# A change to a kernel

A Trainium2 kernel in raw Bass. Each change is traced through the code before it is run; then its result is given, and at the end why.

## The inputs

From the reference program:

~~~python
D_MODEL = 1024
BATCH = 1
SEQ = 1024
DEPTH = 1
CTX_LEN = 256
GRID_W = 64
CHUNK = 128
RET_HEADS = 4
RET_QK_DIM = 128
RET_V_DIM = 128
RET_WIDTH = RET_HEADS * RET_V_DIM
GMLP_GROUPS = 4
GMLP_GROUP_DIM = 128
GMLP_WIDTH = GMLP_GROUPS * GMLP_GROUP_DIM
MIX_WIDTH = RET_WIDTH + GMLP_WIDTH
IN_COLS = 4 * RET_WIDTH + 2 * GMLP_WIDTH
D_FF = 2816
N_MOD = 9
ROPE_BASE = 10000.0
EPS = 1e-6
kernel_name = "hybrid_retention_gmlp_macaron_dit"
_drawn_inputs = setup_inputs
def setup_inputs(seed: int = 0) -> dict:
    key = jax.random.key(seed)
    ks = jax.random.split(key, 20)
    f32 = jnp.float32
    nrm = lambda k, s, sc: jax.random.normal(k, s, f32) * sc
    base_rate = np.log(-np.log(1.0 - 2.0 ** (-5.0 - np.arange(RET_HEADS)))).astype(np.float32)
    ret_decay = jnp.asarray(base_rate)[None, None, :] + nrm(ks[12], (DEPTH, 2, RET_HEADS), 0.05)
    return {
        "x": nrm(ks[0], (BATCH, SEQ, D_MODEL), 1.0),
        "c": nrm(ks[1], (BATCH, D_MODEL), 1.0),
        "ctx": nrm(ks[2], (BATCH, CTX_LEN, D_MODEL), 1.0),
        "c_ctx": nrm(ks[3], (D_MODEL,), 1.0),
        "w_ada": nrm(ks[4], (DEPTH, D_MODEL, N_MOD * D_MODEL), 0.02),
        "b_ada": nrm(ks[5], (DEPTH, N_MOD * D_MODEL), 0.02),
        "norm_g": 1.0 + nrm(ks[6], (DEPTH, 3, D_MODEL), 0.02),
        "ffn1_w1": nrm(ks[7], (DEPTH, D_MODEL, 2 * D_FF), D_MODEL ** -0.5),
        "ffn1_w2": nrm(ks[8], (DEPTH, D_FF, D_MODEL), D_FF ** -0.5),
        "w_in": nrm(ks[9], (DEPTH, D_MODEL, IN_COLS), D_MODEL ** -0.5),
        "ret_decay": ret_decay,
        "gmlp_ws": nrm(ks[10], (DEPTH, GMLP_GROUPS, CHUNK, CHUNK), 0.5 * CHUNK ** -0.5),
        "gmlp_bs": 1.0 + nrm(ks[11], (DEPTH, GMLP_GROUPS, CHUNK), 0.02),
        "w_out": nrm(ks[13], (DEPTH, MIX_WIDTH, D_MODEL), MIX_WIDTH ** -0.5),
        "ffn2_w1": nrm(ks[14], (DEPTH, D_MODEL, 2 * D_FF), D_MODEL ** -0.5),
        "ffn2_w2": nrm(ks[15], (DEPTH, D_FF, D_MODEL), D_FF ** -0.5),
        "final_g": 1.0 + nrm(ks[16], (D_MODEL,), 0.02),
    }
def setup_inputs(seed=0):
    import zlib
    import numpy as np
    out = dict(_drawn_inputs(seed))
    spreads = {}
    factors = {}
    for name, (base, spread) in spreads.items():
        noise = np.random.default_rng([zlib.crc32(name.encode()), seed]).standard_normal(out[name].shape)
        drawn = base * np.exp(spread * noise) if base else spread * noise
        out[name] = __import__('jax').numpy.asarray(drawn.astype(out[name].dtype))
    for name, factor in factors.items():
        out[name] = (out[name] * factor).astype(out[name].dtype)
    return out
~~~

## The kernel

This version passes the check below. Parts that the changes do not touch are left out, as marked.

~~~python
from contextlib import ExitStack
import numpy as np
import concourse.bass as bass
from concourse import mybir
ALU = mybir.AluOpType
ACT = mybir.ActivationFunctionType
F32 = mybir.dt.float32
F32R = mybir.dt.float32r
P = 128
D = 1024
KT = D // P
SEQ, CTX = 1024, 256
FF = 2816
NF = FF // P
HEADS, GROUPS = 4, 4
CHUNK = 128
NCH = SEQ // CHUNK
NMOD = 9
TB = 512
EPS = 1e-6
K_SCALE = float(P) ** -0.5
GRID_W = 64
UC = 256
N_ADA = NMOD * D // UC
ADA_FIRST = 12
NIT = NF // 2
U_FFN1 = 0
U_MIX = U_FFN1 + 4 * NIT
WIN = {"q": 0, "k": 2, "v": 4, "g": 6, "u": 8, "vg": 10}
MIX_UNITS = ([("ctx", "ck", 0), ("ctx", "ck", 1), ("ctx", "cv", 0), ("ctx", "cv", 1)]
             + [("lat", a, p) for p in range(2) for a in ("k", "q", "v")]
             + [("lat", a, p) for a in ("g", "vg", "u") for p in range(2)]
             + [("out", tb, p) for tb in range(2) for p in range(4)])
MIX_ADA = 12
U_FFN2 = U_MIX + len(MIX_UNITS) + 2
C_ABS, C_LOW, C_UP, C_XIF, C_XIB, C_END = 0, 128, 256, 384, 512, 640
Z_LAT, Z_CTX, Z_CHUNK, Z_END = (0, 1), ((2, 3), (4, 5)), 6, 8
BLOCKS = [(1, 0, CTX), (0, 0, TB), (0, TB, TB)]
DVE_SQUARES = 4
DVE_UNIT = 23
NRING = 6
NM = 7
# ... lines 43 to 49 stand in the diff
        if kind == "ctx":
            fills.append((i, a, p, 0))
        elif kind == "out":
            fills += [(i, "out", a, 2 * p + t) for t in range(2)]
        elif a in ("v", "vg"):
            fills += [(i, a, p, j) for j in range(4)]
            if a == "v":
                if p == 0:
                    fills += [(i, "state0", d, 0) for d in range(2)]
                h = 2 * p
                head = lambda h, *names: [(i, name, h, j) for name in names for j in range(2)]
                fills += head(h, "kt", "score", "uf", "ub", "o") + head(h + 1, "kt", "score")
                fills += [(i, "ysum", h, 0)] + head(h + 1, "uf", "ub") + head(h, "yscale") + head(h + 1, "o")
                late = [[(i + 1, "ysum", h + 1, 0)], [(i + 1, "yscale", h + 1, j) for j in range(2)]]
        else:
            for n in range(4):
                t, tb = (n % 2, n // 2) if (a, p) in (("k", 0), ("u", 1)) else (n // 2, n % 2)
                fills.append((i, a, 2 * p + t, tb))
                if a == "u":
                    fills.append((i, "mixed", 2 * p + t, tb))
                if late:
                    fills += late.pop(0)
    return fills
FILLS = mixer_fills()
FILL = {(name, a, b): n for n, (_, name, a, b) in enumerate(FILLS)}
LAST_FILL = [max(n for n, f in enumerate(FILLS) if f[0] == i and f[1] in (a, kind)) for i, (kind, a, _) in enumerate(MIX_UNITS)]
FIRST_FILL = [min(n for n, f in enumerate(FILLS) if f[0] == i) for i in range(len(MIX_UNITS))]
def layer(nc, x, ctx, c2, ada_units, w_units, w2_units, b_ada, norm_g, final_g, decay, ws, bs, cosine, sine, consts, powers, ident, out):
    stack = ExitStack()
    with stack:
        def at(name, shape, dt, offset):
            return nc.alloc_sbuf_tensor_at(name, shape, dt, offset=offset)
        top = [192]
        def keep(name, shape, dt):
            n = 4 * int(np.prod(shape[1:]))
            n += -n % 32
            top[0] += n
            return at(name, shape, dt, top[0] - n)
        X = keep("X", [P, KT, SEQ], F32)
        HH = keep("HH", [P, KT, SEQ], F32R)
        HL = keep("HL", [P, KT, SEQ], F32R)
# ... lines 91 to 109 left out
        R = top[0]
# ... lines 111 to 170 left out
        WVH = at("WVH", [P, NM, 4, P], F32R, R + 49152)
        WVL = at("WVL", [P, NM, 4, P], F32R, R + 63488)
# ... lines 173 to 177 left out
        RAW1 = at("RAW1", [P, KT, UC], F32, R + 32768)
        LAST = [(WVH[:, 3, :, :], WVL[:, 3, :, :]), (WVH[:, 2, :, :], WVL[:, 2, :, :])]
# ... lines 180 to 243 left out
        s_wraw = sem("block_unit_loaded")
        s_raw1 = sem("second_block_unit_loaded")
        s_wsum = sem("weight_sums_ready")
        s_wh = sem("weight_block_high_done")
        s_wl = sem("weight_block_low_done")
        s_m = [sem(f"product{m}_ready") for m in range(NM)]
# ... lines 250 to 265 left out
        s_v = [sem(f"token_sum{v}_ready") for v in range(4)]
        s_vh = [sem(f"token_sum{v}_high_done") for v in range(4)]
        s_vl = [sem(f"token_sum{v}_low_done") for v in range(4)]
# ... lines 269 to 279 left out
                return s_ym, a + 1
            if name == "mixed":
                return s_mx, sum(f[1] == "mixed" for f in FILLS[:n + 1])
            return s_free[n % NRING], sum(FILLS[m][1] not in ("uf", "ub", "ysum", "mixed")
                                          for m in range(n % NRING, n + 1, NRING))
        def scale_bank(place, b):
            return {(0, 2): ST_BANK, (1, 0): PS[2], (1, 2): ST_BANK, (2, 2): PS[4], (3, 2): PS[0]}.get((place, b), RB_BANK)
        def last_release(bank):
            return release(max(n for n in range(len(FILLS)) if n % NRING == bank))
        NORMS = [(0, b) for b in range(3)] + [(1, b) for b in range(3)] + [(2, 1), (2, 2), (3, 1), (3, 2)]
        J = {key: j for j, key in enumerate(NORMS)}
        FFN = [dict(T=3, blocks=BLOCKS, step=0, y=0, v=0, unit=U_FFN1, per=4)]
        y_all = [24 * NIT + 2]
        def mods_done(a):
            return a if a <= ADA_FIRST else ADA_FIRST + (a - ADA_FIRST) // 2
        def highs(u):
            if u >= U_MIX:
                return u - 2 * NIT - (2 if u >= U_MIX + MIX_ADA else 0)
            return 2 * (u // 4) + u % 4
        def mix_unit(i):
            return U_MIX + i + (2 if i >= MIX_ADA else 0)
        def steps(f):
            return [(ft, t) for ft in range(2) for t in range(f["T"])]
        def first_bank(a):
            return a % 4
        def down_bank(s, d):
            return (4, 5, 0, 1)[d % 4] if s else 4 + d % 2
        def tokens(t, b):
            _, t0, n = BLOCKS[b]
            return lambda k: t[:, k, t0:t0 + n]
        def modulated_tile(place, b, k):
            if place == 2:
                return ((B11, B21) if b == 1 else (B12, B22))[k // 4][:, k % 4, :]
            return NB[place][3][k % 4][:, 0:BLOCKS[b][2]]
        def weight_block(m, raw=None):
            raw = WR[:, 0] if raw is None else raw
            gate, up = slice(0, P), slice(P, 2 * P)
            return (raw[:, 0:4, up], raw[:, 4:8, up], ST[:, 1], raw[:, 0:4, gate], ST[:, 0],
                    raw[:, 4:8, gate], ST[:, 2])[m]
        def direct_block(n):
            return weight_block((0, 1, 3, 5)[n])
# ... lines 321 to 326 stand in the diff
            high = (HH[:, k, first], HH[:, 4 + k, first], V2H[:, k, :], HH[:, k, second], V3H[:, k, :],
                    V4H[:, k, :], HH[:, 4 + k, second])[m]
            low = (HL[:, k, first], HL[:, 4 + k, first], V2L[:, k, :], HL[:, k, second], V3L[:, k, :],
                   V4L[:, k, :], HL[:, 4 + k, second])[m]
            return high, low
        def token_sum(v):
            return (B11, B22, B12, B21)[v]
        def product_bank(m, q):
            return PS[((A0, A1)[q], B_, (A0, A1)[q], D_, (A0, A1)[q], (A0, A1)[q], D_)[m]]
        def y_bank(n):
            return PS[2 + n % NYB]
        def streams(b):
            return (XC, HCH, HCL) if b == 0 else (X, HH, HL)
        block = stack.enter_context(nc.Block())
        @block.sync
        def _(sp):
            sp.dma_start(CIN[:, :, :], c2).then_inc(s_c, 16)
            def unit(u, slot):
                sp.dma_start(WR[:, slot], w_units[u]).then_inc(s_raw[slot], 16)
            def first_ada(a):
                if a >= 3:
                    sp.wait_ge(s_ada, a - 2)
                sp.dma_start(WS[:, a % 3], ada_units[a]).then_inc(s_first[a % 3], 16)
            def tokens_in(b):
                _, t0, n = BLOCKS[b]
                dst, src = (XC, ctx) if b == 0 else (X, x)
                sp.dma_start(dst[:, :, t0:t0 + n],
                             src.rearrange("(k p) t -> p k t", p=P)[:, :, t0:t0 + n]).then_inc(s_x[b], 16)
            first_ada(0)
            for dst, src in ((LG[:, :], decay), (IDX[:, :], powers), (BA[:, :, :], b_ada),
                             (NG[:, :, :], norm_g), (FG[:, :], final_g), (ID[:, :], ident)):
                sp.dma_start(dst, src).then_inc(s_const, 16)
            tokens_in(0)
            for a in range(1, ADA_FIRST):
                first_ada(a)
                if a in (2, 4):
                    tokens_in(a // 2)
                if a in (7, 9):
                    unit(U_FFN1 + (a - 7) // 2, (a - 7) // 2)
            def ffn(f, it, w2r, prefetch):
                for j in range(2):
# ... lines 368 to 392 left out
            sp.dma_start(RAW1[:, :, :], w_units[U_FFN2 + 1]).then_inc(s_raw1, 16)
# ... lines 394 to 397 left out
            sp.wait_ge(s_wl, 4)
# ... lines 399 to 401 left out
            with sp.Fori(2, NF - 1) as g:
                sp.wait_ge(s_dl, g)
                down_unit(g)
                sp.wait_ge(s_wl, weights_done(g, 5))
# ... lines 406 to 415 left out
        def _(pool):
            pool.memset(NEGH[:, :], -0.5).then_inc(s_w2lo, 1)
            def low(u):
                unit_low(u % 2, highs(u) + 1)
            def unit_low(slot, count):
                pool.wait_ge(s_hi, count)
                pool.tensor_tensor(WL[:, slot], WR[:, slot], WH[:, slot].bitcast(F32),
                                   ALU.subtract).then_inc(s_lo[slot], 1)
# ... lines 424 to 430 left out
            def norm_low(place, b, first=0, last=KT):
                _, hh, hl = streams(b)
                j = J[place, b]
                for k in range(first, last):
                    pool.wait_ge(s_hh, 8 * j + k + 1)
                    pool.tensor_tensor(tokens(hl, b)(k), modulated_tile(place, b, k), tokens(hh, b)(k).bitcast(F32),
                                       ALU.subtract).then_inc(s_hl, 1)
# ... lines 438 to 442 left out
            low(U_FFN1)
            norm_low(0, 1)
            norm_low(0, 2)
            low(U_FFN1 + 1)
            def ffn(f, it, w2r, w2h, w2l, prefetch):
                for j in range(2):
                    pool.wait_ge(s_w2hi, f["v"] + 2 * it + j + 1)
                    pool.tensor_tensor(w2l[:, j], w2r[:, :], w2h[:, j].bitcast(F32),
                                       ALU.subtract).then_inc(s_w2lo, 1)
# ... lines 452 to 475 left out
                    pool.wait_ge(s_fill, FILL["score", h, 1] + 1)
                    pool.wait_ge(s_q, 2 * h + 1)
                    dst = q
                pool.tensor_tensor(dst, q, XI[:, 4 * d + h, :].unsqueeze(1).to_broadcast([P, NCH, P]),
                                   ALU.mult).then_inc(s_q, 1)
            def cat_low(n):
                k, t0 = n % 8, n // 8 * TB
                pool.wait_ge(s_cath, n + 1)
                src = RET[:, k, t0:t0 + TB] if k < 4 else GM[:, k - 4, t0:t0 + TB]
                pool.tensor_tensor(HL[:, k, t0:t0 + TB], src, HH[:, k, t0:t0 + TB].bitcast(F32),
                                   ALU.subtract).then_inc(s_catl[0], 1)
            low(U_MIX + 5)
            pool.wait_ge(s_exp, 17)
            for n, (i, name, a, b) in enumerate(FILLS):
                if n == FIRST_FILL[i] and 5 <= i < len(MIX_UNITS) - 1 and i + 1 != DVE_UNIT:
                    low(mix_unit(i + 1))
                if (name, b) == ("kt", 0):
                    decay_queries(a, 0)
                if (name, b) == ("score", 1) and a % 2 == 0:
                    decay_queries(a, 1)
                if name == "ysum":
                    power(RS[:, 8:16], MS[:, 8:16], s_ym, a + 1, s_yr)
                    if a % 2 == 0:
                        decay_queries(a + 1, 1)
                if (name, b) == ("vg", 3):
                    power(RS[:, 16:32], MS[:, 16:32], s_lv, a + 1, s_lr)
                if (name, a, b) == ("mixed", GROUPS - 1, 0):
                    for m in range(0, 8, 2):
                        cat_low(m)
                if (name, a, b) == ("out", 0, 1):
                    for m in range(8, 16, 2):
                        cat_low(m)
                if (name, a, b) == ("out", 1, 1):
                    norm_rsqrt(2, 1)
                if (name, a, b) in (("out", 1, 2), ("out", 1, 3)):
                    norm_low(2, 1, 4 * (b - 2), 4 * (b - 1))
            def low_part(slot, src, count):
                pool.wait_ge(s_wh, count)
                pool.tensor_tensor(WVL[:, slot], src, WVH[:, slot].bitcast(F32), ALU.subtract).then_inc(s_wl, 1)
            def weight_low(g, m, raw=None):
                low_part(weight_slot(g, m), weight_block(m, raw), weights_done(g, m))
# ... lines 517 to 522 stand in the diff
                    weight_low(g + 1, m)
# ... lines 524 to 537 stand in the diff
            with pool.Fori(0, NF // 2 - 2) as it:
                for q in range(2):
                    block_period(2 * it + 2 + q)
            block_period(NF - 2)
            weight_low(NF - 1, 6)
            pool.wait_ge(s_dh, NF)
            pool.tensor_tensor(WVL[:, 0:2, :, :], W2R[:, :].rearrange("p (a k c) -> p a k c", a=2, k=4),
                               WVH[:, 0:2, :, :].bitcast(F32), ALU.subtract).then_inc(s_dl, 1)
            for k in range(1, 4):
                pool.wait_ge(s_sqt[0], k + 1)
                if k > 1:
                    pool.wait_ge(s_qt[0], k - 1)
                pool.tensor_tensor(SQT[:, 0, :], SQT[:, 0, :], SQT[:, k, :], ALU.add).then_inc(s_qt[0], 1)
            for b in (1, 2):
                norm_rsqrt(3, b)
        @block.scalar
        def _(act):
            def high(slot, raw_count):
                act.wait_ge(s_raw[slot], raw_count)
                act.activation(WH[:, slot], WR[:, slot], ACT.Copy).then_inc(s_hi, 1)
            def mix_high(i):
                if i >= 2:
                    act.wait_ge(s_fill, LAST_FILL[i - 2] + 1)
                u = mix_unit(i)
                high(u % 2, 16 * (u // 2 + 1))
            def square(place, b, k):
                n, (xs, _, _) = BLOCKS[b][2], streams(b)
                j = J[place, b]
                if 8 * j + k >= 2:
                    act.wait_ge(s_acc, 8 * j + k - 1)
                act.activation(NB[place][0][:, k % 2, 0:n], tokens(xs, b)(k), ACT.Square).then_inc(s_sq, 1)
            def norm_high(place, b, first=0, last=KT):
                _, hh, _ = streams(b)
                j = J[place, b]
                for k in range(first, last):
                    act.wait_ge(s_hf, 8 * j + k + 1)
                    act.activation(tokens(hh, b)(k), modulated_tile(place, b, k), ACT.Copy).then_inc(s_hh, 1)
            act.wait_ge(s_c, 16)
            act.activation(CS[:, :, :], CIN[:, :, :], ACT.Silu).then_inc(s_cs, 1)
            for b in range(3):
                act.wait_ge(s_x[b], 16)
                for k in range(KT):
                    square(0, b, k)
            act.wait_ge(s_const, 16 * 6)
            act.activation(LG[:, :], LG[:, :], ACT.Exp).then_inc(s_exp, 1)
            act.wait_ge(s_lg, 1)
            for dh in range(8):
                act.activation(Z[:, dh, :], IDX[:, :], ACT.Exp, scale=LG[:, dh:dh + 1]).then_inc(s_exp, 1)
            for b in range(3):
                norm_high(0, b)
                if b != 1:
                    high(b // 2, 16)
            def off(f, t):
                s, t0, _ = f["blocks"][t]
                return SEQ if s else t0
            def ffn(f, it, ph, w2r, w2h, prefetch, last=False):
                nsteps = 2 * f["T"]
                order = steps(f)
                for i, (ft, t) in enumerate(order):
                    n = f["step"] + nsteps * it + i
                    nt = f["blocks"][t][2]
                    act.wait_ge(s_gu, n + 1)
                    act.activation(SG[:, i % 2, 0:nt], PS[2 * (i % 2)][:, 0:nt], ACT.Silu).then_inc(s_silu, 1)
                    act.wait_ge(s_prod, n + 3)
                    act.activation(ph[:, ft, off(f, t):off(f, t) + nt], PR[:, i % 2, 0:nt],
                                   ACT.Copy).then_inc(s_ph, 1)
                    if i < 2:
                        if i == 0:
                            act.wait_ge(s_yd, f["y"] + 8 * f["T"] * it + 2)
                        act.wait_ge(s_w2raw, 16 * (f["v"] + i + 1) + 32 * it)
                        act.activation(w2h[:, i], w2r[:, :], ACT.Copy).then_inc(s_w2hi, 1)
                    if (ft, t) == (0, f["T"] - 1) and prefetch:
                        high(0, 8 * (f["unit"] + f["per"]) + 16 + 8 * f["per"] * it)
                if prefetch and not last:
                    high(1, 8 * (f["unit"] + f["per"]) + 16 + 8 * f["per"] * it)
            def down_squares(f, place, t):
                for k in range(KT):
                    act.wait_ge(s_yd, f["y"] + 8 * f["T"] * (NIT - 1) + 8 * t + k + 3)
                    square(place, t + 3 - f["T"], k)
            def high_part(slot, src):
                act.activation(WVH[:, slot], src, ACT.Copy).then_inc(s_wh, 1)
            def weight_high(g, m, raw=None):
                if m in (2, 3, 4, 6):
                    act.wait_ge(s_wsum, 4 * g - 4 + {4: 1, 3: 2, 2: 3, 6: 4}[m])
                high_part(weight_slot(g, m), weight_block(m, raw))
            def next_high(g, m):
                if isinstance(g, int) and g == 2:
                    act.wait_ge(s_m[SLOT1.index(m)], g)
                else:
                    act.wait_ge(s_m[m], g)
                act.wait_ge(s_wraw, 16 * g)
                weight_high(g, m)
            def first_copy(g, q):
                act.wait_ge(s_m[0], g + 1)
                act.activation(PU[:, q, :], product_bank(0, q)[:, :], ACT.Copy).then_inc(s_p1, 1)
            def second_copy(g, q):
                act.wait_ge(s_m[2], g + 1)
                act.activation(U2[:, :], product_bank(2, q)[:, :], ACT.Copy).then_inc(s_u2, 1)
            def third_copy(g, q):
                act.wait_ge(s_m[4], g + 1)
                act.activation(U3[:, :], product_bank(4, q)[:, :], ACT.Copy).then_inc(s_u3, 1)
            def gated_high(g, q, t):
                act.wait_ge(s_fp[t], g + 1)
                src = UP2[:, :] if t else PU[:, q, :]
                act.activation(PXH[:, t * TB:(t + 1) * TB], src, ACT.Copy).then_inc(s_fh[t], 1)
            def token_high(v, k):
                act.wait_ge(s_v[v], k + 1)
                act.activation(token_block((3, 2, 4, 5)[v], k)[0], token_sum(v)[:, k, :], ACT.Copy).then_inc(s_vh[v], 1)
            def silu_second(src):
                act.activation(G2[:, :], src, ACT.Silu).then_inc(s_g2, 1)
            def silu_first(src):
                act.activation(SG1[:, :], src, ACT.Silu).then_inc(s_g1, 1)
            def down_high(g):
                act.wait_ge(s_dr, 16 * g + 16)
                act.activation(W2H[:, :], W2R[:, :], ACT.Copy).then_inc(s_dh, 1)
            def block_period(g, q):
                next_high(g, 6)
                gated_high(g - 1, 1 - q, 1)
                act.wait_ge(s_fl[0], g - 1)
                first_copy(g, q)
                next_high(g + 1, 0)
                next_high(g + 1, 1)
                act.wait_ge(s_c12, g - 1)
                second_copy(g, q)
                next_high(g + 1, 2)
                next_high(g + 1, 3)
                act.wait_ge(s_c22, g - 1)
                third_copy(g, q)
                next_high(g + 1, 4)
                act.wait_ge(s_c22, g)
                silu_second(G2[:, :])
                act.wait_ge(s_m[5], g + 1)
                act.wait_ge(s_fp[0], g)
                silu_first(product_bank(5, q)[:, :])
                next_high(g + 1, 5)
# ... lines 673 to 675 left out
            def last_period(g, q):
                next_high(g, 6)
# ... lines 678 to 684 left out
                act.wait_ge(s_m[1], g + 1)
                act.wait_ge(s_dr, 16 * g + 16)
                act.activation(WVH[:, 0:2, :, :], W2R[:, :].rearrange("p (a k c) -> p a k c", a=2, k=4),
# ... lines 688 to 690 left out
                act.wait_ge(s_m[5], g + 1)
# ... lines 692 to 702 left out
            high(1, 16 * ((U_MIX + 1) // 2 + 1))
# ... lines 704 to 724 left out
            for n, (i, name, a, b) in enumerate(FILLS):
# ... lines 726 to 728 left out
                if name in ("cv", "state0", "v", "vg", "kt", "o", "g", "u"):
                    act.wait_ge(s_fill, n + 1)
                if name == "cv":
                    act.activation(VC[:, :, a * UC:(a + 1) * UC], ps[:, :].rearrange("p (b c) -> p b c", b=2),
                                   ACT.Copy).then_inc(free, 1)
                elif name == "state0":
                    act.activation(S0[:, a, :, :], ps[:, :].rearrange("p (h v) -> p h v", h=HEADS),
                                   ACT.Copy).then_inc(free, 1)
                elif name in ("v", "vg"):
                    dst = V2 if (name, a) == ("vg", 1) else V
                    act.activation(dst[:, 2 * b:2 * b + 2, :], ps[:, :].rearrange("p (b c) -> p b c", b=2),
                                   ACT.Copy if name == "v" else ACT.Gelu_apprx_tanh).then_inc(free, 1)
                elif name == "kt":
                    for d in range(2):
                        act.activation(KZ[d][:, 4 * b:4 * b + 4, :], ps[:, :].rearrange("p (c d) -> p c d", c=4),
                                       ACT.Copy, scale=Z[:, 4 * d + a, Z_LAT[d]:Z_LAT[d] + 1]).then_inc(free if d else s_kz, 1)
                elif name == "o":
                    act.activation(RET[:, a, b * TB:(b + 1) * TB], ps[:, :], ACT.Copy).then_inc(s_oc, 1)
                    act.activation(KF[:, a % 2, b * TB:(b + 1) * TB], ps[:, :], ACT.Square).then_inc(free, 1)
                elif name in ("g", "u"):
                    if n_gate >= 2:
                        act.wait_ge(s_cat, n_gate - 1)
                    act.activation(GU[:, n_gate % 2, :], ps[:, :],
                                   ACT.Silu if name == "g" else ACT.Gelu_apprx_tanh).then_inc(free, 1)
                    n_gate += 1
                if (name, a, b) in (("mixed", GROUPS - 1, 0), ("out", 0, 1)):
                    act.wait_ge(s_fill, FILL["mixed", GROUPS - 1, b])
                    act.wait_ge(s_cat, 14 + 2 * b)
                    t0 = b * TB
                    for k in range(KT):
                        src = RET[:, k, t0:t0 + TB] if k < 4 else GM[:, k - 4, t0:t0 + TB]
                        act.activation(HH[:, k, t0:t0 + TB], src, ACT.Copy).then_inc(s_cath, 1)
                if name == "out" and n > FILL["out", 0, 0]:
                    m = n - FILL["out", 0, 0] - 1
                    act.wait_ge(*release(n - 1))
                    square(2, 1 + m // 8, m % 8)
                if (name, a, b) in (("out", 1, 2), ("out", 1, 3)):
                    norm_high(2, 1, 4 * (b - 2), 4 * (b - 1))
                if (name, a, b) == ("out", 1, 4):
                    act.wait_ge(s_wraw, 16)
                    for n, slot in enumerate(DIRECT):
# ... lines 770 to 776 stand in the diff
            def second_modulated(k):
                j, h = J[2, 2], modulated_tile(2, 2, k)
                act.wait_ge(s_xm, 8 * j + k + 1)
                act.activation(h, h, ACT.Identity, scale=GAIN[:, 2, k, 0:1], bias=MODS[:, 6 * KT + k, 0:1]).then_inc(s_hf, 1)
            down_high(0)
            act.activation(U2[:, 0:1], ID[:, 0:1], ACT.Silu)
            for k in range(4):
                second_modulated(k)
                norm_high(2, 2, k, k + 1)
            act.wait_ge(s_m[5], 1)
            silu_first(PS[B_][:, :])
            for k in range(4, KT):
                second_modulated(k)
# ... lines 790 to 800 stand in the diff
            weight_high(1, 4, RAW1)
# ... lines 802 to 808 stand in the diff
                token_high(2, k)
            gated_high(0, 0, 1)
            second_copy(1, 1)
            act.wait_ge(s_wl, weights_done(1, 5))
            for k in range(4):
                token_high(3, k)
# ... lines 815 to 833 stand in the diff
            block_period(NF - 2, 0)
            last_period(NF - 1, 1)
            act.wait_ge(s_m[6], NF)
            for t in range(2):
                for k in range(KT):
                    act.wait_ge(s_fyd, NYB + 16 * (NF - 1) + 8 * t + k + 1)
                    act.activation(SQT[:, 8 * t + k, :], X[:, k, t * TB:(t + 1) * TB], ACT.Square).then_inc(s_sqt[t], 1)
        @block.vector
        def _(dve):
            chain = [0]
            def link(ins):
                chain[0] += 1
                ins.then_inc(s_chain, 1)
                dve.wait_ge(s_chain, chain[0])
            link(dve.memset(ONES[:, :], 1.0))
            dve.memset(MS[:, :], 0.0).then_inc(s_prod, 2)
            dve.memset(RS[:, :], 0.0).then_inc(s_pl, 2)
            dve.memset(AS[:, 0, 0, :], 0.0).then_inc(s_yd, 2)
            dve.memset(GATE[:, 2], 0.0).then_inc(s_fyd, NYB)
            def add_square(place, b, k):
                n, j = BLOCKS[b][2], J[place, b]
                sq, acc = NB[place][0], NB[place][1]
                dve.wait_ge(s_sq, 8 * j + k + 1)
                if k == 0:
                    if j:
                        dve.wait_ge(s_st, j)
                    ins = dve.tensor_copy(acc[:, 0:n], sq[:, 0, 0:n])
                else:
                    dve.wait_ge(s_acc, 8 * j + k)
                    ins = dve.tensor_tensor(acc[:, 0:n], acc[:, 0:n], sq[:, k % 2, 0:n], ALU.add)
                ins.then_inc(s_acc, 1)
            def add_squares(place, b):
                for k in range(KT):
                    add_square(place, b, k)
            def norm_mean(place, b):
                nb, j = BLOCKS[b][2] // P, J[place, b]
                dve.wait_ge(s_st, j + 1)
                dve.tensor_scalar(MS[:, 0:nb], ST_BANK[:, 0:nb], 1.0 / D, EPS, ALU.mult, ALU.add).then_inc(s_ms, 1)
            def diagonal(nb, rs, dst):
                return dve.tensor_tensor(dst, ID[:, :].unsqueeze(1).to_broadcast([P, nb, P]),
                                         rs.unsqueeze(2).to_broadcast([P, nb, P]), ALU.mult)
# ... lines 875 to 981 left out
            def ffn(f, it, ph, pl, last=False):
                nsteps = 2 * f["T"]
                def low_part(n, i, ft, o, nt):
                    dve.wait_ge(s_ph, n + 1)
                    dve.tensor_tensor(pl[:, ft, o:o + nt], PR[:, i % 2, 0:nt], ph[:, ft, o:o + nt].bitcast(F32),
                                      ALU.subtract).then_inc(s_pl, 1)
# ... lines 988 to 1045 left out
            def unit_low(u):
                dve.wait_ge(s_hi, highs(u) + 1)
                dve.tensor_tensor(WL[:, u % 2], WR[:, u % 2], WH[:, u % 2].bitcast(F32),
                                  ALU.subtract).then_inc(s_lo[u % 2], 1)
# ... lines 1050 to 1081 left out
            def cat_low(b):
                cols = slice(b * TB, (b + 1) * TB)
                for k in range(1, KT, 2):
                    dve.wait_ge(s_cath, 8 * b + k + 1)
                    src = RET[:, k, cols] if k < 4 else GM[:, k - 4, cols]
                    dve.tensor_tensor(HL[:, k, cols], src, HH[:, k, cols].bitcast(F32),
                                      ALU.subtract).then_inc(s_catl[1], 1)
            def weight_sums(g, raw=None):
                a11, a12, a22 = weight_block(0, raw), weight_block(1, raw), weight_block(5, raw)
                s1, s2, s3, s4 = weight_block(3, raw), ST[:, 1], ST[:, 0], ST[:, 2]
                dve.tensor_tensor(s3, a11, s1, ALU.subtract).then_inc(s_wsum, 1)
                dve.wait_ge(s_wsum, 4 * g - 3)
                dve.tensor_tensor(s1, s1, a22, ALU.add).then_inc(s_wsum, 1)
                dve.wait_ge(s_wsum, 4 * g - 2)
                dve.tensor_tensor(s2, s1, a11, ALU.subtract).then_inc(s_wsum, 1)
                dve.wait_ge(s_wsum, 4 * g - 1)
                dve.tensor_tensor(s4, a12, s2, ALU.subtract).then_inc(s_wsum, 1)
            def next_sums(g):
                dve.wait_ge(s_wl, weights_done(g - 1, NM - 1))
# ... lines 1101 to 1103 left out
            for n, (i, name, a, b) in enumerate(FILLS):
# ... lines 1105 to 1163 left out
                elif name == "vg":
# ... lines 1165 to 1173 left out
                    if b == 3:
                        dve.tensor_scalar(MS[:, 16:32], MV[:, :, 1], EPS, None, ALU.add).then_inc(s_lv, 1)
                        dve.wait_ge(s_lr, a + 1)
                        for c in range(NCH):
                            for g in range(2):
                                m = 2 * c + g
                                tile = v[:, c, g * P:(g + 1) * P]
                                ins = dve.tensor_scalar(tile, tile, MV[:, m, 0:1], RS[:, 16 + m:17 + m],
                                                        ALU.subtract, ALU.mult)
# ... lines 1183 to 1198 left out
                elif name == "out":
# ... lines 1200 to 1211 left out
                    if n + 1 == FIRST_FILL[DVE_UNIT - 1]:
# ... lines 1213 to 1215 left out
                        weight_sums(1, RAW1)
# ... lines 1217 to 1219 left out
            def up_first(g, q):
                dve.wait_ge(s_m[1], g + 1)
                dve.wait_ge(s_p1, g)
                dve.tensor_tensor(PU[:, q, :], PU[:, q, :], PS[B_][:, :], ALU.add).then_inc(s_c11, 1)
            def gate_second(g):
                dve.wait_ge(s_m[3], g + 1)
                dve.wait_ge(s_u3, g)
                dve.tensor_tensor(G2[:, :], U3[:, :], PS[D_][:, :], ALU.add).then_inc(s_c22, 1)
            def up_second(g):
                dve.wait_ge(s_m[6], g + 1)
# ... lines 1230 to 1240 left out
            def gated_low(g, q, t):
# ... lines 1242 to 1244 left out
                dve.tensor_tensor(PXL[:, cols], src, PXH[:, cols].bitcast(F32), ALU.subtract).then_inc(s_fl[t], 1)
# ... lines 1246 to 1265 left out
            def last_low(g, q, t):
                dve.wait_ge(s_fh[t], g + 1)
                src = UP2[:, :] if t else PU[:, q, :]
                dve.tensor_tensor(LAST[t][1], src.rearrange("p (k c) -> p k c", k=4), LAST[t][0].bitcast(F32),
                                  ALU.subtract).then_inc(s_fl[t], 1)
# ... lines 1271 to 1275 left out
                for d in range(KT):
                    down(g - 1, 0, d)
                gate_second(g)
                gated(g, q, 0)
                down(g - 1, 1, 0)
                last_low(g, q, 0)
                down(g - 1, 1, 1)
                up_second(g)
                down(g - 1, 1, 2)
                gated(g, q, 1)
                down(g - 1, 1, 3)
                down(g - 1, 1, 4)
                last_low(g, q, 1)
                for d in range(5, KT):
                    down(g - 1, 1, d)
            def token_low(v, k):
                high, low = token_block((3, 2, 4, 5)[v], k)
                dve.wait_ge(s_vh[v], k + 1)
                dve.tensor_tensor(low, token_sum(v)[:, k, :], high.bitcast(F32), ALU.subtract).then_inc(s_vl[v], 1)
            j = J[2, 2]
            dve.wait_ge(s_rb, j + 1)
            for k in range(KT):
                scaled(2, 2, k)
            dve.wait_ge(s_hl, 8 * (J[2, 1] + 1))
            for k in range(4):
                dve.wait_ge(s_hf, 8 * j + k + 1)
                dve.tensor_tensor(B11[:, k, :], B12[:, k, :], B11[:, k, :], ALU.subtract).then_inc(s_v[0], 1)
            dve.wait_ge(s_g1, 1)
            dve.wait_ge(s_m[1], 1)
            dve.tensor_tensor(PU[:, 0, :], SG1[:, :], PS[A0][:, :], ALU.mult).then_inc(s_fp[0], 1)
            for k in range(4):
                high, low = token_block(6, k)
                dve.wait_ge(s_hh, 8 * j + 4 + k + 1)
                dve.tensor_tensor(low, B22[:, k, :], high.bitcast(F32), ALU.subtract).then_inc(s_bl, 1)
            for k in range(4):
                dve.wait_ge(s_hl, 8 * j + k + 1)
                dve.wait_ge(s_v[0], k + 1)
                dve.tensor_tensor(B12[:, k, :], B22[:, k, :], B12[:, k, :], ALU.subtract).then_inc(s_v[2], 1)
            for k in range(4):
                dve.wait_ge(s_v[2], k + 1)
# ... lines 1316 to 1324 stand in the diff
            for k in range(4):
                dve.wait_ge(s_v[3], k + 1)
                token_low(1, k)
            for k in range(4):
                token_low(0, k)
            dve.wait_ge(s_g2, 1)
            dve.wait_ge(s_m[6], 1)
            dve.tensor_tensor(UP2[:, :], G2[:, :], PS[2][:, :], ALU.mult).then_inc(s_fp[1], 1)
            for k in range(4):
                token_low(2, k)
# ... lines 1335 to 1342 stand in the diff
                    gate_second(1)
            up_first(1, 1)
            next_sums(2)
            gated(1, 1, 0)
            gated_low(1, 1, 0)
            with dve.Fori(0, NF // 2 - 2) as it:
                for q in range(2):
                    block_period(2 * it + 2 + q, q)
            block_period(NF - 2, 0)
            last_period(NF - 1, 1)
            for t in range(2):
                for k in range(KT):
                    down(NF - 1, t, k)
                    if t and 1 <= k < 4:
                        dve.wait_ge(s_sqt[1], k + 1)
                        if k > 1:
                            dve.wait_ge(s_qt[1], k - 1)
                        dve.tensor_tensor(SQT[:, 8, :], SQT[:, 8, :], SQT[:, 8 + k, :], ALU.add).then_inc(s_qt[1], 1)
                    if t and k == 5:
                        norm_mean(3, 1)
            norm_diagonal(3, 1)
            norm_out(1, 0, 3)
            norm_mean(3, 2)
            norm_out(1, 3, 5)
            norm_diagonal(3, 2)
            norm_out(1, 5, KT)
            norm_out(2, 0, KT)
        @block.tensor
        def _(pe):
            def mm3(dst, wh, wl, xh, xl, first, last):
                pe.matmul(dst, wh, xh, start=first, stop=False)
                pe.matmul(dst, wh, xl, start=False, stop=False)
                return pe.matmul(dst, wl, xh, start=False, stop=last)
            def norm_sum(place, b):
                j, n, acc = J[place, b], BLOCKS[b][2], NB[place][1]
                pe.wait_ge(s_acc, 8 * (j + 1))
                if j:
                    pe.wait_ge(s_ms, j)
                for c in range(n // P):
                    ins = pe.matmul(ST_BANK[:, c:c + 1], acc[:, c * P:(c + 1) * P], ONES[:, 0:1], start=True, stop=True)
                ins.then_inc(s_st, 1)
# ... lines 1384 to 1440 left out
            def ffn(f, it, ph, pl, w2h, w2l, last=False):
# ... lines 1442 to 1458 left out
                for t in range(T):
# ... lines 1460 to 1462 left out
                    pe.wait_ge(s_pl, f["step"] + 2 * T * it + order.index((1, t)) + 3)
# ... lines 1464 to 1594 left out
            def product(g, q, m, ready=None):
                bank, slot = product_bank(m, q), weight_slot(g, m)
                pe.wait_ge(s_wl, weights_done(g, m))
                for k in range(4):
                    if ready is not None:
                        pe.wait_ge(ready, k + 1)
                    xh, xl = token_block(m, k)
                    first = k == 0 and m in (0, 1, 3)
                    wh, wl = WVH[:, slot, k, :], WVL[:, slot, k, :]
# ... lines 1604 to 1606 left out
                ins.then_inc(s_m[m], 1)
            def direct(bank, t, n, done=None, ready=None, base=0):
                slot, half = DIRECT[n], n % 2
                cols = slice(t * TB, (t + 1) * TB)
                pe.wait_ge(s_wl, n + 1)
                for k in range(4):
                    if ready is not None:
                        pe.wait_ge(ready, base + k + 1)
                    ins = mm3(PS[bank][:, :], WVH[:, slot, k, :], WVL[:, slot, k, :], HH[:, 4 * half + k, cols],
# ... lines 1616 to 1618 left out
            def down(g, t, after=lambda d: None, last=False):
# ... lines 1620 to 1622 left out
                for d in range(KT):
# ... lines 1624 to 1627 left out
                    if last:
                        wh, wl = WVH[:, d // 4, d % 4, :], WVL[:, d // 4, d % 4, :]
# ... lines 1630 to 1655 left out
            direct(A0, 0, 0, s_m[0])
            norm_sum(2, 2)
            direct(A0, 0, 1, s_m[1])
            norm_scale(2, 2)
            direct(B_, 0, 2)
            direct(B_, 0, 3, s_m[5])
# ... lines 1662 to 1666 left out
            direct(2, 1, 0, s_m[2], s_hl, 8 * J[2, 2])
            direct(3, 1, 2, s_m[4])
            direct(2, 1, 1, s_m[6], s_bl)
            direct(3, 1, 3, s_m[3])
            pe.wait_ge(s_p1, 1)
            product(1, 1, 2, s_vl[1])
            pe.wait_ge(s_ms, J[2, 2] + 1)
            product(1, 1, 3, s_vl[0])
# ... lines 1675 to 1678 left out
            product(1, 1, 4, s_vl[2])
            down(0, 1)
            pe.wait_ge(s_u3, 1)
            product(1, 1, 5, s_vl[3])
# ... lines 1683 to 1783 left out
~~~

## The check

Each version is built for the chip and then run in the instruction-level simulator with its race detector on. The run must end, and the outputs must be finite and agree with the reference within bounds. A version can fail by a data race, a semaphore race, a deadlock, NaN or inf, wrong values, a read of memory that it has not written, or a refusal by the build. The simulator fills memory that was never written with NaN and refuses most reads of bytes that still belong to an earlier tile. The race detector takes semaphore waits and drains, with what follows from them, as order. Queue order serves between TensorE's matmuls and transposes, except in the row-tile case below; on another engine it does not order a compute instruction's write after an earlier compute instruction's read, whatever the distance. It also counts as data races, when nothing orders them, two engines on one PSUM bank and 32-partition quadrant, reads included; two matmuls from different row tiles of one tiling mode into one bank and quadrant; and two Pool instructions in which different Q7 cores both read or both write the same 16 partitions, the cores being counted from each operand's start partition. A wait on an engine's compute instruction covers its earlier compute instructions. Most reads of SBUF or PSUM bytes last written under another tensor's name are refused, padding included.

## Change 1, to the kernel above

~~~diff
--- before.py
+++ after.py
@@ -43,7 +43,8 @@
 A0, B_, A1, D_ = 0, 1, 7, 6
 NYB = 4
 DIRECT = (2, 3, 4, 5)
-SLOT1 = (0, 1, 6, 2, 3, 5, 4)
+SLOT1 = (0, 1, 4, 2, 3, 5, 6)
+ORDER1 = (0, 1, 6, 2, 3, 4, 5)
 def mixer_fills():
     fills, late = [], []
     for i, (kind, a, p) in enumerate(MIX_UNITS):
@@ -321,6 +322,8 @@
         def weight_slot(g, m):
             return SLOT1[m] if isinstance(g, int) and g == 1 else m
         def weights_done(g, m):
+            if isinstance(g, int) and g == 1:
+                return 4 + ORDER1.index(m) + 1
             return NM * g + m - 2
         def token_block(m, k):
             first, second = slice(0, TB), slice(TB, SEQ)
@@ -517,6 +520,10 @@
             def down_low(g):
                 pool.wait_ge(s_dh, g + 1)
                 pool.tensor_tensor(W2L[:, :], W2R[:, :], W2H[:, :].bitcast(F32), ALU.subtract).then_inc(s_dl, 1)
+            def token_low(v, k):
+                high, low = token_block((3, 2, 4, 5)[v], k)
+                pool.wait_ge(s_vh[v], k + 1)
+                pool.tensor_tensor(low, token_sum(v)[:, k, :], high.bitcast(F32), ALU.subtract).then_inc(s_vl[v], 1)
             def block_period(g):
                 weight_low(g, 6)
                 for m in range(6):
@@ -524,14 +531,16 @@
                 down_low(g)
             for n, slot in enumerate(DIRECT):
                 low_part(slot, direct_block(n), n + 1)
-            for m in range(3):
+            for m in ORDER1[:3]:
                 weight_low(1, m, RAW1)
             norm_rsqrt(2, 2)
             down_low(0)
             norm_low(2, 2, 0, 4)
             pool.wait_ge(s_wl, weights_done(1, 3))
-            for m in range(4, NM):
+            for m in ORDER1[5:]:
                 weight_low(1, m, RAW1)
+            for k in range(4):
+                token_low(3, k)
             for m in range(6):
                 weight_low(2, m)
             down_low(1)
@@ -770,7 +779,7 @@
                         high_part(slot, direct_block(n))
                 if (name, a, b) == ("out", 1, 5):
                     act.wait_ge(s_raw1, 16)
-                    for m in range(3):
+                    for m in ORDER1[:3]:
                         weight_high(1, m, RAW1)
             act.wait_ge(*release(len(FILLS) - 1))
             square(2, 2, 7)
@@ -790,11 +799,11 @@
                 norm_high(2, 2, k, k + 1)
             gated_high(0, 0, 0)
             first_copy(1, 1)
-            act.wait_ge(s_m[2], 1)
+            act.wait_ge(s_m[4], 1)
+            weight_high(1, 2, RAW1)
             weight_high(1, 3, RAW1)
             for k in range(4):
                 token_high(1, k)
-            act.wait_ge(s_m[4], 1)
             for k in range(4):
                 token_high(0, k)
             act.wait_ge(s_m[6], 1)
@@ -802,7 +811,6 @@
             act.wait_ge(s_m[3], 1)
             silu_second(PS[3][:, :])
             weight_high(1, 5, RAW1)
-            weight_high(1, 6, RAW1)
             for k in range(4):
                 act.wait_ge(s_vl[0], k + 1)
                 act.wait_ge(s_v[1], k + 1)
@@ -815,19 +823,18 @@
             next_high(2, 0)
             next_high(2, 1)
             third_copy(1, 1)
-            next_high(2, 2)
-            next_high(2, 3)
+            for m in range(2, 5):
+                next_high(2, m)
             act.wait_ge(s_c22, 1)
             act.wait_ge(s_fp[1], 1)
             silu_second(G2[:, :])
             act.wait_ge(s_m[5], 2)
             act.wait_ge(s_fp[0], 1)
             silu_first(product_bank(5, 1)[:, :])
+            next_high(2, 5)
             act.wait_ge(s_fy, 16)
             down_high(1)
             gated_high(1, 1, 0)
-            next_high(2, 4)
-            next_high(2, 5)
             with act.Fori(0, NF // 2 - 2) as it:
                 for q in range(2):
                     block_period(2 * it + 2 + q, q)
@@ -1316,9 +1323,11 @@
                 dve.wait_ge(s_bl, k + 1)
                 dve.tensor_tensor(B22[:, k, :], B22[:, k, :], B11[:, k, :], ALU.subtract).then_inc(s_v[1], 1)
             gated_low(0, 0, 0)
-            dve.wait_ge(s_wh, weights_done(1, 3))
-            dve.tensor_tensor(WVL[:, SLOT1[3]], weight_block(3, RAW1), WVH[:, SLOT1[3]].bitcast(F32),
-                              ALU.subtract).then_inc(s_wl, 1)
+            dve.wait_ge(s_wl, weights_done(1, ORDER1[2]))
+            for m in (2, 3):
+                dve.wait_ge(s_wh, weights_done(1, m))
+                dve.tensor_tensor(WVL[:, SLOT1[m]], weight_block(m, RAW1), WVH[:, SLOT1[m]].bitcast(F32),
+                                  ALU.subtract).then_inc(s_wl, 1)
             for k in range(4):
                 dve.wait_ge(s_v[1], k + 1)
                 dve.tensor_tensor(B21[:, k, :], B21[:, k, :], B22[:, k, :], ALU.subtract).then_inc(s_v[3], 1)
@@ -1335,8 +1344,6 @@
             gated_low(0, 0, 1)
             for d in range(KT):
                 down(0, 0, d)
-                if d % 2:
-                    token_low(3, d // 2)
             for d in range(KT):
                 down(0, 1, d)
                 if d == 1:
~~~

### Trace

1. Hunks, in order.
- `SLOT1` becomes (0,1,4,2,3,5,6): block 1's m=2 moves from slot 6 to 4, and m=6 from 4 to 6. `ORDER1`=(0,1,6,2,3,4,5) is new.
- `weights_done(1,m)` becomes 5 + the index of m in `ORDER1`. It is used on `s_wh` and `s_wl`.
- Pool gains `token_low`, touching B21, V4H, V4L, `s_vh[3]`, `s_vl[3]`.
- Pool's block 1 lows become 0,1,6, then a wait, then 4,5, then `token_low(3,0..3)`.
- ACT's early highs become 0,1,6.
- ACT waits on `s_m[4]` instead of `s_m[2]`, then does highs 2 and 3. The later `s_m[4]` wait and `weight_high(1, 6)` go.
- ACT does `next_high(2, 2..4)` together, and `next_high(2, 5)` before `down_high(1)`.
- DVE waits on `s_wl`, then makes lows 2 and 3.
- DVE loses `token_low(3, ...)`.

2. Counting `s_wh`. Four direct highs give 4. ACT then runs 0,1,6 (5,6,7), 2,3 (8,9), 4 (10), 5 (11). `weights_done(1,·)` gives 0→5, 1→6, 6→7, 2→8, 3→9, 4→10, 5→11. Block 2 starts at 7*2+0-2 = 12, and `next_high(2,0..5)` makes 12..17. The counts agree.

3. Counting `s_wl`, which two engines increment. Pool's four direct lows and 0,1,6 reach 7. DVE runs `dve.wait_ge(s_wl, weights_done(1, ORDER1[2]))`, that is 7, before incrementing to 8 and 9. Pool resumes after `pool.wait_ge(s_wl, weights_done(1, 3))`, which is 9, and makes 10 and 11. Can a wait be met by different increments? Each handover has a wait at exactly the other engine's last value, so every value has one maker. Block 2's lows follow on Pool alone. No semaphore race appears.

4. Are the slots free? `DIRECT` puts n=0..3 in slots 2,3,4,5. On PE the last direct uses are `direct(2, 1, 0, s_m[2], ...)` for slot 2, `direct(3, 1, 2, s_m[4])` for slot 4, `direct(2, 1, 1, s_m[6], ...)` for slot 3 and `direct(3, 1, 3, s_m[3])` for slot 5. ACT writes slot 4 (m=2) and slot 2 (m=3) after `s_m[4]`≥1, and that wait covers the earlier `s_m[2]` matmuls; the Trainium skill's TensorE page has matmuls completing in program order. Slot 3 (m=4) follows `s_m[6]`, and slot 5 (m=5) follows `s_m[3]`. The WVL halves wait on `s_wh` and inherit those waits. Slots 0, 1 and 6 are not direct slots and were already the early three before. Closed.

5. Is ST ready for the early m=6? `weight_high(1,6)` waits `s_wsum`≥4. DVE runs `weight_sums(1, RAW1)` under `if n + 1 == FIRST_FILL[DVE_UNIT - 1]`. Unit 22 is ("out",1,2), whose first fill is (out,1,4), so the sums are issued at (out,1,3). ACT needs them at (out,1,5). The fourth sum waits for the previous three. Pool's low 6 waits `s_wh`≥7, after ACT's read. ST[:,2] is therefore written before both reads.

6. `token_high(0)` overwrites HH[:,k,second], which the second-half directs n=0 and n=2 read. The removed later `s_m[4]` wait guarded this, but the same wait now stands earlier in ACT's queue. Could the earlier wait deadlock? `direct(3, 1, 2)` needs the `s_hl` values from `norm_low(2, 2, 0, 4)`, which Pool runs before its wait for 9. Nothing printed on that path needs highs 2 or 3 or `token_high(1)`; `product(1, 1, 2, s_vl[1])` is after all directs. PE lines 1662-1666 are left out and untouched by the diff. No printed cycle is found.

7. `next_sums(2)` waits `weights_done(1, NM - 1)`, formerly 11 and now only 7. It overwrites ST[:,0..2] while block 1's lows 2 (ST[:,1]) and 4 (ST[:,0]) may be pending. Is that a race? Before it, DVE runs `gate_second(1)` at d == 1, with `dve.wait_ge(s_u3, g)`, so `s_u3`≥1. That comes from ACT's `third_copy(1, 1)`, which waits `s_m[4]`≥2; PE's `product(1, 1, 4, ...)` waits `s_wl`≥10, so Pool's lows 6 and 4 are complete. DVE's own low 2 made `s_wl`=8, awaited by `product(1,1,2)` earlier on PE. ACT's `third_copy` also follows all block 1 highs and its wait `s_wl`≥11. Every ST reader is ordered before the overwrite, by that chain rather than by the weakened count.

8. RAW1 and V4H: ACT waits `weights_done(1, 5)` before `token_high(3)`, now 11 instead of 10. m=5 is now the last low, so 11 still covers all conversions that read RAW1 (0,1,3,5). Pool reaches low 5 with `s_wh`≥11, which ACT issued earlier. No cycle.

9. Pool's `token_low(3,k)`. B21 is written by DVE with `s_v[3]`; `token_high(3,k)` precedes it, and Pool waits `s_vh[3]`≥k+1. Whether `token_high` itself waits `s_v[3]` is answered by its line `act.wait_ge(s_v[v], k + 1)`. Pool reads B21 and V4H in SBUF and writes V4L in SBUF, which is legal on GpSimd, with no PSUM operand. If V4L shares bytes with RAW1, the route low 5 → `s_wl`=11 → ACT → `s_vh[3]` orders Pool's own earlier read too. The placement of V4L and B21 is left out; no conflict is printed. `s_vl[3]` now has Pool as its only maker, and `product(1, 1, 5, s_vl[3])` consumes it.

10. Removing DVE's `token_low(3)` removes its `s_vh[3]` waits. Until `gate_second(1)`, DVE only runs `gated_low` and `down`, whose printed context needs nothing from `s_vh[3]`. At `gate_second(1)`, `s_u3` implies ACT is past `token_high(3)`. Its G2 write after DVE's own earlier G2 read (UP2) is ordered by `s_fp[1]` → ACT `gated_high(0, 0, 1)` → `s_u3`. Closed.

11. Block 2 highs. `SLOT1.index(m)` gives waits `s_m[0]`, `s_m[1]`, `s_m[3]`, `s_m[4]`, `s_m[2]`, `s_m[5]` at 2 for slots 0..5: exactly the block 1 owners. Slot 6 is next written by `block_period`'s `next_high(g, 6)`, first with g=2, waiting `s_m[6]`≥2; its block 1 owner is now m=6, which matches. In a middle trip, such as g=10, the unchanged formulas apply; the last, g=21, also has no case for 1.

12. Progress of the moved highs. `next_high(2,2)` needs `s_wsum`≥7, from DVE's `next_sums(2)`, itself needing `s_u3`≥1, which ACT gives earlier with `third_copy`. `next_high(2,4)` needs `s_wsum`≥5 and `s_m[2]`≥2. `product(1,1,5)` needs Pool's `token_low(3)`, which is before Pool's block 2 lows. ACT's `next_high(2,5)` comes after a wait on the same `s_m[5]`≥2. `down_high(1)` follows it, and Pool's `down_low(1)` follows low (2,5), the same order. No cycle.

13. Weighing: slots, counts, handovers and moved reads all close. The riskiest access is `weight_sums(2)` overwriting ST after the wait fell to 7; it is held by `dve.wait_ge(s_u3, g)` in `gate_second(1)`. Remaining doubt rests on left-out overlays and PE lines. The forecast is a pass.

Verdict before the run: it passes the check (chance of passing: 83 in 100).

### Result

The version failed with a data race.

~~~text
RaceCondition: Single-core race (core 0)
WRITE(WR_52) without proper synchronization with prior op READ(WR_52) which is DVE instruction #1414, but this WRITE is only synchronized with DVE instructions through #1413. The current op is SDMA packets on HWDGE queue of SP (qSPDynamicHW) engines 0,1,2,3,4,5,6,7,8,9,10,11,12,13,14,15 (#125 on engine 0).
Prior Instruction I-3571 : DVE TensorTensor wait:S[weight_sums_ready]>=7 out=[dt.float32@ST_127_set+1024:[[1536, 128], [1, 512]]] in=[dt.float32@WR_52_set+1152:[[4096, 128], [256, 4], [1, 128]], dt.float32@ST_127_set+512:[[1536, 128], [1, 512]]] op=AluOpType.subtract  update:S[weight_sums_ready]++1
Current Instruction I-340 :  SP DMACopy out=[dt.float32@WR_52_set:[[4096, 128], [1, 2048]], R64[SP_bcreg0_lo:SP_bcreg0_hi]] in=[dt.float32@w_units_set:R[SP_tmp_338][[2048, 128], [1, 2048]], R64[SP_bcreg0_lo:SP_bcreg0_hi]] queue=qSPDynamicHW mode=Copy oob_is_err=True cce_op=AluOpType.bypass single_packet=False ant_dge_precooked=True  update:S[block_unit_loaded]+=16
~~~

## Trying a fix

The write is SP's load into `WR`. The read is DVE #1414, the fourth sum of `weight_sums(2)`: `WR`+1152 is `weight_block(1)`, and the wait for 7 is `4 * g - 1`. SP's loop first runs with g=2 and waits `s_dl`>=2 and `s_wl`>=17. The 17th low, made by Pool, needs `s_wh`>=17, made by ACT's `next_high(2, 5)`. ACT's latest DVE wait is then `s_wsum`>=7 in `next_high(2, 2)`, which covers sums through the third, #1413. Before the change, `gated_high(1, 1, 0)` stood ahead of `next_high(2, 5)`; its `s_fp[0]`>=2 comes from `gated(1, 1, 0)`, after `next_sums(2)`. Moving `next_high(2, 5)` forward lost that. `down_high(1)` preceded `gated_high` already, so `s_dh` never helped. The repair can put `s_wsum`>=8 ahead of high 17; a wait there keeps the new order.

~~~diff
--- before.py
+++ after.py
@@ -832,4 +832,5 @@
             act.wait_ge(s_fp[0], 1)
             silu_first(product_bank(5, 1)[:, :])
+            act.wait_ge(s_wsum, 8)
             next_high(2, 5)
             act.wait_ge(s_fy, 16)
~~~

The fourth sum makes `s_wsum` 8, so the order runs DVE, ACT high 17, Pool low 17, SP load. No deadlock should follow: ACT already waits for 7, and DVE issues the fourth sum on that same count. The next sums wait for `s_wl`>=18, after this wait. No count or space changes. The loop's text is unchanged; the remaining risk is a second hidden fault in left-out overlays around the moved `token_low(3)`. Chance of passing: 86 in 100.

The patched version passed the check.

The run confirms that a wait for the fourth sum ahead of high 17 closes the race and leaves every moved line in its new place; the patched version was not run on a chip. It is a cure. It gives up the chance of high 5 starting before that sum is done. SP could instead wait for `s_wsum`>=4g in its loop, before reloading `WR`; no run tested that.

## Why change 1 failed

The deciding rule is the check's: semaphore waits, with what follows from them, are what orders SP's load after a read on DVE. The waits ahead of a reload free a buffer only if together they cover each compute instruction that reads it. Before the change the wait inside `gated_high(1, 1, 0)` supplied this for the fourth sum. The Trainium skill's overview page calls unsynchronised concurrent access to the same memory a real hazard, so on a chip the sum could read bytes of the next unit; how often that would happen was not measured.

The trace in hindsight. Step 12 took up the moved `next_high(2, 4)` and `next_high(2, 5)` but tested them only for deadlock, ending "No cycle." It did not ask what other order their old place after `gated_high(1, 1, 0)` carried. Step 7 protected ST from being overwritten, and step 8 counted the conversions that read RAW1, but no step asked who still reads WR when SP reloads it.

SP's reload of `WR` itself stands in left-out lines, and the message shows it; the waits in SP's loop, the four sums and the moved highs are printed. Listing DVE's four sums against the map `{4: 1, 3: 2, 2: 3, 6: 4}` shows that the sum which reads a12 in WR is awaited only by m=6, while `sp.wait_ge(s_wl, weights_done(g, 5))` stops at m=5.

Step 13's "slots, counts, handovers and moved reads all close" was therefore false: the racing read was not itself moved, but the count that frees WR came to be reached without it. Step 13 also named the ST overwrite as the riskiest access and left the remaining doubt to left-out lines. The recounted `s_wh`, `s_wl` and slot numbers of steps 2, 3 and 11 hold.

To carry over. When a conversion is moved ahead of a wait and its count later frees a DMA buffer, list every reader of that buffer and check that the count, or another wait ahead of the reload, still implies each one. Here that includes the sum whose result only a later part (m=6) consumes.
